# A change to a kernel

A Trainium2 kernel in Tile. Each change is traced through the code before it is run; then its result is given, and at the end why.

## The inputs

From the reference program:

~~~python
D_MODEL = 1024
BATCH = 1
SEQ = 256
DEPTH = 2
GRID_W = 64
CTX_LEN = 256
RET_HEADS = 4
RET_HD = 128
RET_W = RET_HEADS * RET_HD
RET_CHUNK = 128
RET_GN_EPS = 1e-5
NA_HEADS = 8
NA_HD = 64
NA_W = NA_HEADS * NA_HD
NA_KR_MAX = 8
NA_KC = 16
MIX_W = RET_W + NA_W
IN_W = 4 * RET_W + 3 * NA_W
RWKV_HD = 64
RWKV_HEADS = D_MODEL // RWKV_HD
DECAY_LORA = 64
AAA_LORA = 64
GATE_LORA = 160
RWKV_GN_EPS = 64e-5
FFN_HIDDEN = 2816
N_EXPERTS = 8
TOP_K = 2
EXPERT_HIDDEN = 3584
N_EVEN = (DEPTH + 1) // 2
N_ODD = DEPTH // 2
ROPE_BASE = 10000.0
NORM_EPS = 1e-6
F32 = jnp.float32
kernel_name = 'hybrid_retention_natten_rwkv7_moe_dit'
~~~

The reference program's inputs, by name, type and shape:

~~~text
x: float32 [1, 256, 1024]
c: float32 [1, 1024]
ctx: float32 [1, 256, 1024]
c_ctx: float32 [1024]
ada_w: float32 [2, 1024, 6144]
ada_b: float32 [2, 6144]
norm_mix_w: float32 [2, 1024]
norm_ffn_w: float32 [2, 1024]
ev_w_in: float32 [1, 1024, 3584]
ev_ret_decay_f: float32 [1, 4]
ev_ret_decay_b: float32 [1, 4]
ev_ret_gn_w: float32 [1, 512]
ev_na_qn_w: float32 [1, 64]
ev_na_kn_w: float32 [1, 64]
ev_na_rpb: float32 [1, 8, 15, 31]
ev_w_out: float32 [1, 1024, 1024]
ev_ffn_w13: float32 [1, 1024, 5632]
ev_ffn_w2: float32 [1, 2816, 1024]
od_mu: float32 [1, 6, 1024]
od_w_rkv: float32 [1, 3, 1024, 1024]
od_w0: float32 [1, 2, 1024]
od_w1: float32 [1, 2, 1024, 64]
od_w2: float32 [1, 2, 64, 1024]
od_a0: float32 [1, 2, 1024]
od_a1: float32 [1, 2, 1024, 64]
od_a2: float32 [1, 2, 64, 1024]
od_g1: float32 [1, 1024, 160]
od_g2: float32 [1, 160, 1024]
od_k_k: float32 [1, 1024]
od_k_a: float32 [1, 1024]
od_r_k: float32 [1, 1024]
od_ln_w: float32 [1, 1024]
od_ln_b: float32 [1, 1024]
od_w_o: float32 [1, 1024, 1024]
od_router: float32 [1, 1024, 8]
od_moe_w13: float32 [1, 8, 1024, 7168]
od_moe_w2: float32 [1, 8, 3584, 1024]
~~~

## The kernel

This version passes the check below. Parts that the changes do not touch are left out, as marked.

~~~python
from contextlib import ExitStack
import concourse.bass as bass
import concourse.tile as tile
from concourse import mybir
from concourse._compat import with_exitstack
F32 = mybir.dt.float32
F32R = mybir.dt.float32r
BF16 = mybir.dt.bfloat16
I32 = mybir.dt.int32
AF = mybir.ActivationFunctionType
ALU = mybir.AluOpType
AX = mybir.AxisListType
PSUM = bass.MemoryType.PSUM
D = 1024
KC = 8
ADA_PE = (4, 5, 6)
NTOK = 512
LAT = 256
FFC = 22
NE = 8
EH = 3584
# ... lines 22 to 28 stand in the diff
VOFF, NV = {}, 0
for _n, _w in _VCOLS:
    VOFF[_n] = NV
    NV += _w
_CCOLS = [("ident", 128), ("blkones", 128), ("iota", 128), ("tri", 128), ("mask", 256), ("reset", 512),
          ("tokcol", 8)]
COFF, NC_A = {}, 0
# ... lines 36 to 43 left out
class Plan:
    def __init__(self, bufs):
        self.bufs, self.units, self.count = bufs, [], {}
        self.written, self.readers, self.users = {}, {}, {}
    def new(self, tag):
        n = self.count[tag] = self.count.get(tag, -1) + 1
        return tag, n
    def add(self, eng, cost, fn, r=(), w=(), mb=0, after=()):
# ... lines 52 to 62 left out
        for x in (*r, *w):
            if x[0] in self.bufs:
                assert self.count[x[0]] - x[1] < self.bufs[x[0]], x
                old = x[1] - self.bufs[x[0]]
                while old >= 0 and (x[0], old) not in self.users:
# ... lines 68 to 70 left out
        self.units.append((eng, cost, fn, deps - {i, None}, mb))
    def run(self):
        units = self.units
        n = len(units)
        after = [[] for _ in range(n)]
        for i, x in enumerate(units):
            for j in x[3]:
                after[j].append(i)
# ... lines 79 to 85 left out
        at, start, on = [0.0] * n, [0.0] * n, [None] * n
# ... lines 87 to 99 left out
        for _ in range(n):
# ... lines 101 to 135 left out
def body(ctx: ExitStack, tc: tile.TileContext, A, out, dbg=None):
    nc = tc.nc
    V, S, G, T = nc.vector, nc.scalar, nc.gpsimd, nc.tensor
    cp = ctx.enter_context(tc.tile_pool(name="cp", bufs=1))
# ... lines 140 to 145 left out
    ps = ctx.enter_context(tc.tile_pool(name="ps", bufs=8, space=PSUM))
    def bank(name="bank"):
        return ps.tile([128, 512], F32, tag="bank", name=name)
# ... lines 149 to 170 left out
    ident = ccol("ident")
# ... lines 172 to 181 left out
    xs = [cp.tile([128, KC, LAT], F32, name="xl"), cp.tile([128, KC, LAT], F32, name="xc")]
    def load_raw(ap, n=2048):
        raw = wq.get("rp", wq["p"]).tile([128, 2048], F32, tag="raw", name="raw", bufs=wq["raw"])
        nc.sync.dma_start(raw[:, :n], ap)
        return raw
    def split(src, shape, tag, eng=None, bufs=None, pool=None, n=None):
# ... lines 188 to 196 left out
        T.matmul(dst, ah, bh, start=start, stop=False)
        T.matmul(dst, ah, bl, start=False, stop=False)
        T.matmul(dst, al, bh, start=False, stop=stop)
# ... lines 200 to 207 left out
    def ws_split(raw, j, kn=KC, eng=None):
# ... lines 209 to 244 left out
        raw = load_raw(A["ada"][l, b])
# ... lines 246 to 255 left out
        raw = load_raw(A["adac"][i]).rearrange("p (k m) -> p k m", k=KC)
# ... lines 257 to 279 left out
    def rms_rstd(pool, n, b=None):
# ... lines 281 to 284 left out
        rs = pool.tile([128, NTOK], F32, tag="rs", name="rs", bufs=1)
# ... lines 286 to 288 left out
    def norm_mod(pool, l, which, n, hf=None, ssq=None, lo_eng=None, each=None):
        rs = rms_rstd(pool, n, ssq)
# ... lines 291 to 296 left out
        for k in range(KC):
# ... lines 298 to 301 left out
            if hf is None:
                f = pool.tile([128, NTOK], F32, tag="tmp", name="nf", bufs=5)
                dst = [f[:, s * LAT:(s + 1) * LAT] for s in range(ns)]
            else:
                dst = hf(k)
# ... lines 307 to 328 left out
    with tc.tile_pool(name="st", bufs=1) as wq["rp"]:
# ... lines 330 to 342 left out
        raw = load_raw(A["w_rq"][0])
# ... lines 344 to 348 left out
    at = ExitStack()
# ... lines 350 to 387 left out
    def ev_nqk(which):
# ... lines 389 to 404 left out
        two = []
        return f
    def tm_linear(name, dst, between=None):
        banks = [bank("tm") for _ in range(4)]
        for kh in range(2):
# ... lines 410 to 445 left out
        S.activation(e1, dc[0], AF.Exp, scale=lg[:, h:h + 1])
        S.activation(e2, dc[1], AF.Exp, scale=lg[:, 4 + h:5 + h])
# ... lines 448 to 514 left out
        S.activation(f, yt, AF.Copy, scale=vcol("gnw", h))
    mf, live = {}, []
# ... lines 517 to 585 left out
    def residual(l, gate, n, ssq=None):
# ... lines 587 to 601 left out
    ws_linear(wblocks("w_outa", 0, 2), lambda k: mix[k], NTOK, residual(0, 2, NTOK), per_block=4, kn=4,
              between=att_tick)
# ... lines 604 to 614 left out
    for gi, gk in enumerate((8, 8, 6)):
        hid = []
# ... lines 617 to 639 left out
    NP, NG = 2, 4
# ... lines 641 to 672 left out
    def mixed(s, k, n, tag, bufs, pool, eng=None):
# ... lines 674 to 681 left out
    def k_outer(ap, s, nm, n):
        raw = load_raw(ap, nm * 1024)
        ws = [split(raw[:, j * 1024:(j + 1) * 1024].rearrange("p (k m) -> p k m", k=KC), [128, KC, 128], "w",
# ... lines 685 to 696 left out
    def ev_k(m, b):
# ... lines 698 to 702 left out
        S.activation(kr, b, AF.Copy, scale=vcol("k_k", m))
        S.activation(sq, kr, AF.Square)
        def rest():
            b2 = bank("kss")
            T.matmul(b2, blkones, sq, start=True, stop=True)
            V.tensor_scalar(sq, b2, 1e-24, None, op0=ALU.max)
            S.activation(sq, sq, AF.Ln, scale=65536.0)
            tc.keep_in_program_order(S.activation(sq, sq, AF.Exp, scale=-0.5, bias=eps6[:, 3:4]))
            V.scalar_tensor_tensor(kr, kr, -1.0, sq, op0=ALU.mult, op1=ALU.mult)
# ... lines 712 to 715 left out
    for b in range(2):
        raw = load_raw(A["wk"][b])
        ws4 += [ws_split(raw, j) for j in range(2)]
    kb = [bank("kb") for _ in range(4)]
    xk = []
    def k_chunk(k):
        x2 = xx[:, k].rearrange("p (s t) -> p s t", s=2)
        G.tensor_add(x2, hpad[:, k, :, 0:LAT], hpad[:, k, :, 2:LAT + 2])
        V.scalar_tensor_tensor(x2, x2, 0.5, hv[k], op0=ALU.mult, op1=ALU.subtract)
        xk.append(mixed(1, k, NTOK, "xa", 8, pp, eng=V))
# ... lines 726 to 730 left out
    late.extend([ev_later(m, kb[m]) for m in range(4)])
    ws_linear(wblocks("wk", 2, 4), lambda k: xk[k], NTOK, lambda m, b: ev_later(4 + m, b))
    b, = k_outer(A["lora1"][0], 3, 1, NTOK)
# ... lines 734 to 737 left out
    b, = k_outer(A["lora1"][1], 4, 1, NTOK)
    S.copy(lora[:, 1], b)
    nc.scalar.dma_start(dlora, lora)
    xr = [mixed(0, k, LAT, "xr", 8, hpp) for k in range(KC)]
    rts = [xs[1][:, p] for p in range(KC)]
    xv = []
    def next_xv():
        if len(xv) < KC:
            xv.append(mixed(2, len(xv), NTOK, "xa", 8, pp))
    ws_linear(wblocks("wr", 0, NG), lambda k: xr[k], LAT, lambda m, b: S.copy(rts[m], b[:, :LAT]) and None, between=next_xv)
    flush_late()
    bs = k_outer(A["g1"], 5, 2, LAT)
# ... lines 750 to 752 left out
    ph.close()
    wps.close()
    open_weights(2, 2, reuse_waits="tile")
    rw = ExitStack()
    rw.enter_context(tc.manual_schedule())
    gp_ = rw.enter_context(tc.tile_pool(name="gp", bufs=1, reuse_waits="tile"))
# ... lines 759 to 765 stand in the diff
    pieces = [(p, z) for p in range(KC) for z in range(2)]
    ch3 = lambda a: a.rearrange("p (c t) -> p c t", t=CH)
    og = xs[1]
    MAP = dict(lo=("rp", [128, 2, NTOK], 1), lo2=("rp", [128, 2, 128], 2), sa=("rp", [128, 2, NTOK], 2), Y=("rp", [128, 2, NTOK], 2), Lc=("rp", [128, NTOK], 2),
               X0=("rp", [128, NTOK], 2), PR=("rp", [128, LAT], 2), BK=("rp", [128, 8, 2, CH], 2),
               XR=("rp", [128, 1280], 3), bon=("rp", [128, LAT], 2), SK=("rp", [128, 4, 2, CH], 2),
               TK=("rp", [128, 8, 128], 1), vf=("rp", [128, 2, NP, 64], 2),
               Lt=("gp", [128, 8, NP, CH], 1), Ld=("gp", [128, 2, 8, NP, CH], 1), Lo=("gp", [128, 8, NP, 32], 2),
               un=("gp", [128, 32, 32], 1), um=("gp", [128, 32, 32], 1), ut=("gp", [128, 256], 1),
               wt=("gp", [128, 512], 1),
               UV=("bp", [128, 2, 4, 2, 128], 2), Sd=("bp", [128, NP * 64], 3), rec=("bp", [128, 2, W_LAT + 128], 3), X=("bp", [128, NP * 128], 2),
               ro=("ro", [128, 4, 512], 1), mu=("ro", [128, 3, 2, NP, 2], 1),
               lnt=("bp", [128, 2, NP, 2, 64], 1), vt=("bp", [128, 2, 2, NP, 64], 1),
               Yo=("ro", [128, 2, KC, 2, 64], 1),
# ... lines 780 to 786 stand in the diff
               bp3=("ps", [128, 512], 2), bg=("ps", [128, 512], 1), bxu=("ps", [128, 512], 2),
               bsn=("ps", [128, 512], 2), by=("ps", [128, 512], 1))
    pl_ = Plan({k: v[2] for k, v in MAP.items()})
    u, new = pl_.add, pl_.new
# ... lines 791 to 797 stand in the diff
        if k not in slots:
            pl = {"rp": rp, "gp": gp_, "wp": wq["p"], "ps": ps}.get(pool) or pools[pool]
            slots[k] = pl.tile(shape, F32R if b[0] in SPLIT else F32, tag="bank" if pool == "ps" else SAME.get(b[0], f"{b[0]}{k[1]}"),
                               name=f"{b[0]}{k[1]}", **({} if pool == "ps" else {"bufs": 1}))
        return slots[k]
    def values(g):
        raw = new("raw")
        u("SP", .1, lambda: nc.sync.dma_start(t(raw), A["wv"][g]), w=[raw], mb=1)
        wh, wl = [new("wh"), new("wh")], [new("wl"), new("wl")]
        for i in range(2):
            src = lambda i=i: t(raw)[:, i * 1024:(i + 1) * 1024].rearrange("p (k m) -> p k m", k=4)
            u("ACT", .95, lambda i=i, src=src: S.copy(t(wh[i]), src()), r=[raw], w=[wh[i]])
            u(either(1.1), 0, lambda e, i=i, src=src: VG[e].tensor_sub(t(wl[i]), src(), t(wh[i]).bitcast(F32)), r=[raw, wh[i]],
              w=[wl[i]])
        for t2 in range(2):
            b = new("bg")
            def unit(i, tt, t2=t2, b=b):
                o = (2 * t2 + tt) * 128
                for k in range(4):
                    mm3(t(b)[:, tt * 256:(tt + 1) * 256], xv[4 * i + k][0][:, o:o + 128], xv[4 * i + k][1][:, o:o + 128],
                        t(wh[i])[:, k], t(wl[i])[:, k], i == 0 and k == 0 and tt == 0, i == 1 and k == 3 and tt == 1)
            def out(tt, f, b=b):
                S.copy(t(f), t(b)[:, tt * 256:(tt + 1) * 256].rearrange("p (a h i) -> p h a i", h=2, a=NP))
            for i in range(2):
                for tt in range(2):
                    u("PE", 1.4, lambda i=i, tt=tt, f=unit: f(i, tt), r=[wh[i], wl[i], ("xv",)], w=[b])
# ... lines 824 to 831 left out
    def decays(i, d):
# ... lines 833 to 836 left out
        if z == 0:
            lo2s[p] = new("lo2")
            u("SP", .1, lambda lo2=lo2s[p]: nc.sync.dma_start(
                t(lo2), A["lora2"].rearrange("p (a d) -> p a d", a=2)[:, :, p * 128:(p + 1) * 128]), w=[lo2s[p]], mb=.13)
        lo2 = lo2s[p]
        for j in range(2):
# ... lines 843 to 845 left out
            u("ACT", .6, lambda j=j, b=b: S.activation(t(sa)[:, j], t(b), AF.Tanh, scale=.5,
                                                       bias=hb[:, j * 16 + z * 8 + p:j * 16 + z * 8 + p + 1]), w=[b, (*sa, j)])
        u({"ACT": .45, "POOL": 1.0}, 0, lambda e: (S.activation(t(sa)[:, 0], t(sa)[:, 0], AF.Copy, scale=.5, bias=.5) if e == "ACT" else
                   VG[e].tensor_scalar(t(sa)[:, 0], t(sa)[:, 0], .5, .5, op0=ALU.mult, op1=ALU.add)), w=[sg])
# ... lines 850 to 853 left out
        u("DVE", .62, lambda: V.tensor_tensor_scan(t(Lc), ccol("reset"), t(sa)[:, 0], 0.0, op0=ALU.mult, op1=ALU.add),
          r=[sg], w=[Lc])
        for j, x in enumerate((X0, al)):
            u("ACT", .6, lambda j=j, x=x: S.activation(t(X0) if j == 0 else t(sa)[:, 1], t(sa)[:, 1], AF.Identity,
                                                       scale=bka[:, j, p:p + 1], bias=bka[:, 2 + j, p:p + 1]),
# ... lines 859 to 897 left out
            u("DVE", .4, lambda: V.scalar_tensor_tensor(t(bon), t(bon), vcol("r_k", p), rts[p], op0=ALU.mult,
                                                        op1=ALU.mult), r=[("rts", p)], w=[(*bon, 0), (*bon, 1)])
    def products(i, d):
# ... lines 901 to 911 left out
        dst = lambda: t(Lt)[:, :, pl] if z == 0 else t(Ld)[:, 1, :, pl]
# ... lines 913 to 925 left out
            u("DVE", .35, lambda h=h, bv=bv: V.tensor_mul(XAv(XR)[HR[1 - h], 0:4, h], bv()[HR[1 - h], :, 0],
                                                         mk(0, HR[1 - h], 4)), w=[b, (*XR, 1 - h, h, 0)])
            u("DVE", .35, lambda h=h, bv=bv: V.tensor_mul(t(SK)[:, :, h], bv()[:, :, 1], mk(1, slice(0, 128), 4)),
              w=[b, (*SK, h)])
# ... lines 930 to 942 left out
                u("DVE", .35, lambda h=h, v=v: V.tensor_mul(XAv(XR)[HR[1 - h], 4:8, h], v()[HR[1 - h]],
                                                           mk(0, HR[1 - h], 4)), w=[b, (*XR, 1 - h, h, 1)])
# ... lines 945 to 984 left out
    def solve(g):
# ... lines 986 to 1004 left out
            u({"DVE": c, "POOL": 2 * c}, 0, lambda e, n=n, s=s, tv=tv: VG[e].tensor_mul(
                tv(), t(un)[:, s + 1:, s:s + 1].to_broadcast([128, n, s + 1]),
                t(um)[:, s:s + 1, :s + 1].to_broadcast([128, n, s + 1])), r=[un, um], w=[ut])
            u({"DVE": c, "POOL": 2 * c}, 0, lambda e, s=s, tv=tv: VG[e].tensor_add(t(um)[:, s + 1:, :s + 1], t(um)[:, s + 1:, :s + 1], tv()), r=[ut],
              w=[um])
# ... lines 1010 to 1019 left out
        for z in range(2):
# ... lines 1021 to 1034 left out
            def second(z=z, b2=b2):
                for c in range(8):
                    for pl in range(NP):
                        o = (c * NP + pl) * 32
                        for h in range(2):
                            rhs = Mt[r2[h], 0, c, pl, 32:64] if z == 0 else M[r1[h], 1, c, pl, 0:32]
                            T.matmul(t(b2)[rb[z][h], o:o + 32], t(wt)[ra[z][h], o:o + 32], rhs, start=True, stop=True)
            u("PE", 1.05, second, r=[*ms, ("Mt", 0), ("Mt", 1), (*wt, z)], w=[b2])
            def back(z=z, b2=b2):
                for h in range(2):
                    dst = cl(Mt[r1[h], 0])[:, :, 32:64] if z == 0 else cl(M[r2[h], 1])[:, :, 0:32]
# ... lines 1046 to 1060 left out
    YO = ("Yo", 0)
    def recurrence(g):
        gp = slice(g * NP, (g + 1) * NP)
        direct = g == NG - 1
        UVs = {}
        def load_v(seg):
            UV = UVs[seg] = new("UV")
# ... lines 1068 to 1072 left out
        for n in range(8):
# ... lines 1074 to 1106 left out
            for z in range(2):
                oi, nx = ([(*UVs[1 - k // 4], "own", k, z, h) for h in range(2)] if k < 8 else None for k in (n, n + 1))
                src = [(*rec, z), *[(*UV, "V", z, h) for h in range(2)], *oi]
# ... lines 1110 to 1173 left out
            if seg == 0:
                for z in range(2):
                    def take_y(z=z, yb=yb, n=n, ci=ci):
                        q = HR[ci[z] % 2]
                        yv = t(YO)[q, ci[z] // 2, gp].rearrange("p a h i -> p h a i")
                        src = t(yb)[q, :256].rearrange("p (h a i) -> p h a i", h=2, a=NP)
# ... lines 1180 to 1190 left out
    def readout(g):
        gp = slice(g * NP, (g + 1) * NP)
# ... lines 1193 to 1205 left out
        def gate():
# ... lines 1207 to 1220 left out
        ys = lambda k: t(YO)[:, k, gp].rearrange("p a h i -> p (a h) i")
        mk = lambda j, k: t(mu)[:, j, k].rearrange("p a h -> p (a h)")
        for k in range(2):
            u("DVE", .35, lambda k=k: V.tensor_reduce(mk(0, k), ys(k), axis=AX.X, op=ALU.add),
              r=[("Yc", g, 2 * k), ("Yc", g, 2 * k + 1)], w=[(*mu, 0)])
        u("DVE", .08, lambda: V.tensor_scalar(fl(t(mu)[:, 0]), fl(t(mu)[:, 0]), 1.0 / 64, None, op0=ALU.mult), w=[(*mu, 0)])
        for k in range(2):
            u("DVE", .35, lambda k=k: V.tensor_sub(
                t4(yn)[:, k].rearrange("p a h i -> p (a h) i"), ys(k),
                mk(0, k).rearrange("p (a b) -> p a b", b=1).to_broadcast([128, n8, 64])), r=[(*mu, 0)], w=[yn])
        u("ACT", .52, lambda: S.activation(y3(t4(y2)), y3(t4(yn)), AF.Square), r=[yn], w=[y2])
        u("DVE", .62, lambda: V.tensor_reduce(fl(t(mu)[:, 1]), y3(t4(y2)), axis=AX.X, op=ALU.add), r=[y2], w=[(*mu, 1)])
        u("DVE", .08, lambda: V.tensor_scalar(fl(t(mu)[:, 2]), fl(t(mu)[:, 1]), 1.0 / 64, 64e-5, op0=ALU.mult, op1=ALU.add),
          r=[(*mu, 1)], w=[(*mu, 2)])
        u("POOL", 1.6, lambda: rsqrt_small(fl(t(mu)[:, 2])), w=[(*mu, 2)])
        u("DVE", .62, lambda: V.tensor_mul(
            yw(t4(yn)), yw(t4(yn)), t(lnt)[:, 0].rearrange("p b h i -> p (b h i)").rearrange(
                "p (a w) -> p a w", a=1).to_broadcast([128, 2, W])), r=[lnt, y2], w=[yn])
        u("DVE", .62, lambda: V.tensor_mul(y3(t4(yn)), y3(t4(yn)), col(t(mu)[:, 2])), r=[(*mu, 2)], w=[yn])
# ... lines 1240 to 1245 left out
        def turn():
            for pl in range(NP):
                for k in range(2):
                    o = pl * LAT + k * 128
                    T.transpose(t(tb)[:, o:o + 128], t4(yn)[:, k, pl].rearrange("p h i -> p (h i)"), ident)
        u("PE", .8, turn, r=[yn], w=[tb])
        u("DVE", .62, lambda: V.tensor_mul(og[:, gp].rearrange("p a t -> p (a t)"), t(tb), tg(gs)), r=[gs],
          w=[tb, *[("rts", p) for p in range(g * NP, g * NP + NP)]])
    ts = ExitStack()
    ogi = {}
    x0 = xs[0]
# ... lines 1257 to 1270 left out
    def cut_rest():
        pr.close()
        pools["tp"] = ts.enter_context(tc.tile_pool(name="tp", bufs=1, reuse_waits="tile"))
    def tail():
        wb, wbl, LD = new("wbh"), new("wbl"), new("Ld")
# ... lines 1276 to 1279 left out
            u("DVE", .35, lambda: V.scalar_tensor_tensor(x0[:, m], t(b)[:, :LAT], mcol[1, 0][:, 16 + m:17 + m], x0[:, m],
                                                         op0=ALU.mult, op1=ALU.add), w=[b, ("x", m)])
        rwt, rs = new("rw"), new("rs")
        b0 = new("bg")
        def shift():
            for k in range(KC):
                T.matmul(t(b0)[:, :NE], sh[:, k:k + 1].to_broadcast([128, 128]), rt[:, k], start=(k == 0), stop=(k == KC - 1))
        u("PE", 1.8, shift, r=[TP], w=[b0])
        u("ACT", .1, lambda: S.copy(shl, t(b0)[:, :NE]), w=[b0, ("shl",)])
        for j in range(4):
            for i in range(2):
# ... lines 1291 to 1293 left out
                u("SP", .1, lambda j=j, i=i, tw=tw: nc.sync.dma_start(tw().rearrange("p k c -> p (k c)"),
                                                                       A["wo"][j][:, i * 1024:i * 1024 + 1024]),
                  r=[TP], w=[raw], mb=.52)
                h, l = new("wah"), new("wal")
                split_to(lambda h=h: t(h), lambda l=l: t(l), lambda tw=tw: tw()[:, :6], h, l, .85, [raw])
                split_to(lambda m=m: t(wb)[:, m], lambda m=m: t(wbl)[:, m], lambda tw=tw: tw()[:, 6:],
                         (*wb, m), (*wbl, m), .35, [raw])
# ... lines 1301 to 1309 left out
        for m in range(KC):
            b = new("bp3")
            def rest(m=m, b=b):
                for k in range(2):
                    mm3(t(b)[:, :LAT], t(wb)[:, m, k], t(wbl)[:, m, k], t(ogi[6 + k][0]), t(ogi[6 + k][1]), k == 0, k == 1)
            u("PE", .66, rest, r=[(*wb, m), (*wbl, m), *ogi[6], *ogi[7]], w=[b])
            residual_add(m, b)
            sq, yx = ssa if m == 0 else (*UN, m % 2), (*UN, 2 + m % 2)
            u("ACT", .3, lambda m=m, yx=yx: S.activation(tu(yx), x0[:, m], AF.Copy, scale=al[:, m:m + 1]), r=[("x", m)],
              w=[yx])
            u("ACT", .3, lambda m=m, sq=sq: S.activation(tu(sq), x0[:, m], AF.Square), r=[("x", m)], w=[sq])
            if m:
                u(either(.35), 0, lambda e, sq=sq: VG[e].tensor_add(t(ssa), t(ssa), tu(sq)), r=[sq], w=[ssa])
            def turn(m=m, yx=yx):
                for k in range(2):
                    T.transpose(t(yb[2 * k + m // 4])[:, m % 4 * 128:m % 4 * 128 + 128], tu(yx)[:, k * 128:k * 128 + 128],
                                ident)
            def logits(m=m, yx=yx):
                for k in range(2):
                    T.matmul(t(lg)[:, k * NE:k * NE + NE], tu(yx)[:, k * 128:k * 128 + 128], rt[:, m],
                             start=m == k == 0, stop=m == KC - 1 and k == 1)
            u("PE", .25, turn, r=[yx], w=[yb[m // 4], yb[2 + m // 4]])
            u("PE", .43, logits, r=[yx], w=[lg])
        u(None, 0, open_expert_weights, after=[k for k, v in MAP.items() if v[0] == "tp"], w=[("wp",)])
        sb = new("bg")
        def sums():
            for k in range(2):
                T.matmul(t(sb)[:, k:k + 1], t(ssa)[:, k * 128:k * 128 + 128], ones[:, 0:1], start=True, stop=True)
        u("PE", .43, sums, r=[ssa], w=[sb])
# ... lines 1339 to 1354 stand in the diff
        sv = lambda: t(same)[:, :128].rearrange("p (k e f) -> p k e f", k=2, e=NE)
        def pairs(i):
            a = rw_(0).rearrange("p k (e f) -> p k e f", f=1) if i else rw_(0).rearrange("p k (f e) -> p k f e", f=1)
            return a.to_broadcast([128, 2, NE, NE])
        lows = low.rearrange("p (k e) f -> p k e f", k=1).to_broadcast([128, 2, NE, NE])
        for k in range(2):
            u("DVE", .09, lambda k=k: V.scalar_tensor_tensor(
                rw_(0)[:, k], t(lg)[:, k * NE:k * NE + NE], t(rs)[:, 0, k:k + 1], shl, op0=ALU.mult, op1=ALU.add),
              r=[("shl",), (*rs, 0)], w=[lg, (*rwt, 0)])
        u("DVE", .2, lambda: V.tensor_tensor(sv(), pairs(0), pairs(1), op=ALU.is_equal), r=[(*rwt, 0)], w=[same])
        u("DVE", .2, lambda: V.tensor_tensor(mv(0), pairs(0), pairs(1), op=ALU.is_gt), r=[(*rwt, 0)], w=[(*more, 0)])
        u("DVE", .2, lambda: V.tensor_mul(mv(1), sv(), lows), r=[same], w=[(*more, 1)])
        u("DVE", .35, lambda: V.tensor_reduce(rw_(1).rearrange("p k e -> p (k e)"), tu(more).rearrange(
            "p (a b) -> p a b", b=2 * NE), axis=AX.X, op=ALU.add), r=[(*more, 0), (*more, 1)], w=[(*rwt, 1)])
        rb, ib = new("bg"), new("wt")
        before = lambda i: t(ib).bitcast(BF16)[:, i * 128:i * 128 + 128]
        selb = lambda i: t(ib).bitcast(BF16)[:, 256 + i * NE:256 + i * NE + NE]
        u("POOL", .3, lambda: G.tensor_copy(before(0), ccol("tri")), r=[TP], w=[(*ib, 0)])
        u("POOL", .3, lambda: G.tensor_copy(before(1), ones), r=[TP], w=[(*ib, 1)])
        def ranks():
            for k in range(3):
                for v in range(min(k + 1, 2)):
                    T.matmul(t(rb)[:, k * NE:k * NE + NE], before(v != k), selb(v), start=(v == 0),
                             stop=(v == min(k, 1)))
        chosen = lambda dst: V.tensor_scalar(dst, rw_(1).rearrange("p k e -> p (k e)"), 1.5, None, op0=ALU.is_lt)
        u("DVE", .08, lambda: chosen(t(ib).bitcast(BF16)[:, 256:256 + 2 * NE]), r=[(*rwt, 1)], w=[(*ib, 2)])
        u("DVE", .08, lambda: chosen(t(sel).rearrange("p k e -> p (k e)")), r=[(*rwt, 1)], w=[sel])
        u("PE", .5, ranks, r=[(*ib, i) for i in range(3)], w=[rb])
        u("DVE", .09, lambda: V.tensor_copy(t(rank).rearrange("p t e -> p (t e)"), t(rb)[:, :2 * NE]), w=[rb, rank])
        u("DVE", .09, lambda: V.tensor_copy(t(cnt)[:, :NE], t(rb)[:, 2 * NE:3 * NE]), w=[rb, cnt])
        u("DVE", .09, lambda: V.tensor_reduce(t(cnt)[:, NE:], t(cnt)[:, :NE], axis=AX.X, op=ALU.max), w=[cnt])
        u("DVE", .09, lambda: V.tensor_copy(cnti, t(cnt)), w=[cnt])
        b3 = lambda a: a.rearrange("p (a b) -> p a b", b=1).to_broadcast([128, 2, NE])
        R = [(*rs, 1)]
        def small(fn, eng="DVE", r=(), w=()):
            u(eng, .09, fn, r=r, w=[*R, *w])
        small(lambda: V.tensor_reduce(rv(1), rw_(0), axis=AX.X, op=ALU.max), r=[(*rwt, 0)])
        small(lambda: V.tensor_sub(rw_(2), rw_(0), b3(rv(1))), r=[(*rwt, 0)])
        small(lambda: S.activation(rw_(3), rw_(2), AF.Exp), "ACT")
        small(lambda: V.tensor_mul(rw_(4), rw_(3), t(sel)), r=[sel])
# ... lines 1395 to 1413 stand in the diff
    def ring_load(i):
        nc.sync.dma_start(ring[i // 2 % (RING // 2)][:, i % 2], order[i % len(order)])
    def to_experts():
        bs.close()
        add_ring(wps.enter_context(tc.tile_pool(name="wr", bufs=1, side="right", reuse_waits="tile")), RAWS)
    def open_expert_weights():
        ts.close()
        add_ring(wps.enter_context(tc.tile_pool(name="ws", bufs=1, side="right", reuse_waits="tile")), RAWS2)
    def switch():
        wps.close()
        pa.close()
        pools["ro"] = wps.enter_context(tc.tile_pool(name="ro", bufs=1, side="right", reuse_waits="tile"))
        pools["bp"] = bs.enter_context(tc.tile_pool(name="bp", bufs=1, side="right", reuse_waits="tile"))
# ... lines 1427 to 1435 left out
    ds = [{} for _ in pieces]
# ... lines 1437 to 1454 left out
      after=[k for k, v in MAP.items() if v[0] == "bp"])
    load_early = lambda a, b, r, w=(): [u("SP", .1, lambda i=i: ring_load(i), r=r, w=[("early", i), *w], mb=1) for i in range(a, b)]
    load_early(0, RAWS, [MQ])
    tail()
    load_early(RAWS, RAWS + RAWS2, [("wp",)])
    pl_.run()
    rw.close()
    l1.close()
# ... lines 1463 to 1489 stand in the diff
        first = 128 * blk
        base = blk * len(order)
        if blk:
            V.tensor_scalar(rank, rank, float(-first), None, op0=ALU.add)
        def slots(dst, t, e, n):
            V.tensor_scalar(dst, ccol("iota", 0, n).rearrange("p (a s) -> p a s", a=1).to_broadcast([128, dst.shape[1], n]),
                            rank[:, t, e:e + 1], sel[:, t, e:e + 1], op0=ALU.is_equal, op1=ALU.mult)
# ... lines 1497 to 1513 stand in the diff
                    dst = x[:, m].rearrange("p e s -> p (e s)")
                    if k:
                        S.activation(dst, src, AF.Identity, bias=sh[:, m:m + 1])
# ... lines 1517 to 1551 stand in the diff
            h, lo = wcut[cuts[0] % NW]
            S.copy(h, src)
# ... lines 1554 to 1612 stand in the diff
                if x >= 2:
# ... lines 1614 to 1630 stand in the diff
                                       op0=ALU.mult, op1=ALU.add)
        loaded = RING
# ... lines 1633 to 1695 stand in the diff
        experts(1)
    me.close()
    wps.close()
def _consts():
    import numpy as np
    f = np.float32
# ... lines 1702 to 1705 left out
    put("ident", np.eye(128, dtype=f))
# ... lines 1707 to 1718 left out
    for i in range(128):
        base, r = i // 64 * 64, i % 64
        if r < 32:
            perm[base + r + 32, i] = -1.0
        else:
            perm[base + r - 32, i] = 1.0
# ... lines 1725 to 1739 left out
def prep(inp):
# ... lines 1741 to 1748 left out
    o["ada"] = C(g["ada_w"].transpose(0, 2, 1).reshape(2, 24, 2, 128, D).transpose(0, 1, 3, 2, 4).reshape(2, 24, 128, 2048))
# ... lines 1750 to 1752 left out
    two = lambda v: np.concatenate([v, v])[:, None]
    bc = lambda v: np.broadcast_to(v, (128, 4))
    o["lower"] = C(np.broadcast_to((np.arange(NE)[None] < np.arange(NE)[:, None]).astype(f).reshape(NE * NE), (128, NE * NE)))
    parts = [col(g["ada_b"][0]), col(g["ada_b"][1]), col(g["norm_mix_w"][0]), col(g["norm_mix_w"][1]),
# ... lines 1757 to 1761 left out
    def ws(w, pb=2):
# ... lines 1763 to 1782 left out
    ro = qr[None] - qr[:, None] + 7
# ... lines 1784 to 1800 left out
    m13 = g["od_moe_w13"][0].reshape(NE, 2, 4, 128, 2, 14, 256)
# ... lines 1802 to 1804 left out
def kernel(**inputs):
# ... lines 1806 to 1810 left out
    A = {n: nc.dram_tensor("in_" + n, a.shape, mybir.dt.from_np(a.dtype), kind="ExternalInput").ap()
# ... lines 1812 to 1816 left out
    got = np.asarray(r.results[0]["out_0"])
    return np.ascontiguousarray(got.transpose(2, 1, 0).reshape(1, LAT, D))
~~~

## The check

Each version is built for the chip and then run in the instruction-level simulator with its race detector on. The run must end, and the outputs must be finite and agree with the reference within bounds. A version can fail by a data race, a semaphore race, a deadlock, NaN or inf, wrong values, a read of memory that it has not written, or a refusal by the build. The simulator fills memory that was never written with NaN and refuses most reads of bytes that still belong to an earlier tile. Tile gives a tile its slot at its first write; tiles of one tag take their slots in the order in which the code first writes them, while other ready work may be reordered; a deadlock over slots is found when the kernel is built.

## Change 1, to the kernel above

~~~diff
--- before.py
+++ after.py
@@ -22,7 +22,7 @@
 CH = 64
 DECAY_C = 0.6065306597126334
 LN2 = 0.6931471805599453
-RAWS, RAWS2, RAWS3 = 8, 4, 2
+RAWS, RAWS2 = 8, 4
 _VCOLS = [("ada_b0", 48), ("ada_b1", 48), ("nmw0", 8), ("nmw1", 8), ("nfw0", 8), ("nfw1", 8),
           ("gnw", 4), ("qnw", 1), ("knw", 1), ("mu", 48), ("w0", 16), ("a0", 16), ("k_k", 8), ("k_a", 8),
           ("r_k", 8), ("decf", 4), ("decb", 4)]
@@ -759,7 +759,7 @@
     bs, pr = ExitStack(), ExitStack()
     rp = pr.enter_context(tc.tile_pool(name="rp", bufs=1, reuse_waits="tile"))
     pools = {}
-    SPLIT = ("wh", "wl", "ogh", "ogl", "wah", "wal", "wbh", "wbl", "hth", "htl")
+    SPLIT = ("wh", "wl", "ogh", "ogl", "wah", "wal", "wbh", "wbl", "xs1")
     M = gp_.tile([128, 2, 8, NP, CH], F32, name="M")
     Mt = gp_.tile([128, 2, 8, NP, CH], F32, name="Mt")
     PC = q1.tile([128, 2, 8, KC], F32, name="PC")
@@ -780,7 +780,7 @@
                ogh=("tp", [128, LAT], KC), ogl=("tp", [128, LAT], KC), wo=("tp", [128, KC, 128], 2),
                wah=("tp", [128, 6, 128], 2), wal=("tp", [128, 6, 128], 2), wbh=("tp", [128, KC, 2, 128], 1),
                wbl=("tp", [128, KC, 2, 128], 1), ssa=("gp", [128, LAT], 1),
-               hth=("ro", [128, 2, D], 1), htl=("ro", [128, 2, D], 1), rw=("gp", [128, 5, 2, NE], 1),
+               ht=("ro", [128, 2, D], 1), xs1=("ro", [128, 2, KC, 128], 1), rw=("gp", [128, 5, 2, NE], 1),
                rs=("gp", [128, 4, 2], 1), sel=("ro", [128, 2, NE], 1), gate=("ro", [128, 2, NE], 1),
                rank=("ro", [128, 2, NE], 1), cnt=("ro", [128, NE + 1], 1),
                raw=("wp", [128, 2048], wq["raw"]), wh=("wp", [128, 4, 256], wq["w"]), wl=("wp", [128, 4, 256], wq["w"]),
@@ -791,7 +791,7 @@
     slots = {}
     VG = {"DVE": V, "POOL": G}
     either = lambda c: {"DVE": c, "POOL": 2 * c}
-    SAME = {"hth": "Yo0", "htl": "ro0"}
+    SAME = {"ht": "Yo0", "xs1": "ro0"}
     def t(b):
         pool, shape, n = MAP[b[0]]
         k = b[0], b[1] % n
@@ -1339,16 +1339,13 @@
         rv = lambda i: t(rs)[:, i]
         u("DVE", .08, lambda: V.tensor_scalar(rv(0), t(sb)[:, 0:2], 1.0 / D, 1e-6, op0=ALU.mult, op1=ALU.add), w=[sb, (*rs, 0)])
         u("POOL", .8, lambda: rsqrt_small(rv(0)), w=[(*rs, 0)])
-        hth, htl = new("hth"), new("htl")
+        ht = new("ht")
         sel, gate, rank, cnt = (new(n) for n in ("sel", "gate", "rank", "cnt"))
         for k in range(2):
             for half in range(2):
                 b, c = yb[2 * k + half], slice(half * 512, half * 512 + 512)
-                u("ACT", .5, lambda k=k, b=b, c=c: S.activation(t(hth)[:, k, c], t(b), AF.Copy, scale=t(rs)[:, 0, k:k + 1]),
-                  r=[(*rs, 0)], w=[b, (*hth, k, half)])
-                u("DVE", .65, lambda k=k, b=b, c=c: V.scalar_tensor_tensor(
-                    t(htl)[:, k, c], t(b), t(rs)[:, 0, k:k + 1], t(hth)[:, k, c].bitcast(F32), op0=ALU.mult,
-                    op1=ALU.subtract), r=[(*rs, 0), (*hth, k, half)] + ([sel] if k else []), w=[b, (*htl, k, half)])
+                u("ACT", .5, lambda k=k, b=b, c=c: S.activation(t(ht)[:, k, c], t(b), AF.Copy, scale=t(rs)[:, 0, k:k + 1]),
+                  r=[(*rs, 0)], w=[b, (*ht, k, half)])
         rw_ = lambda i: t(rwt)[:, i]
         more, same = (*UN, 0), new("ut")
         mv = lambda i: tu(more).rearrange("p (k e i f) -> p k e i f", k=2, e=NE, i=2)[:, :, :, i]
@@ -1395,19 +1392,27 @@
         small(lambda: V.tensor_reduce(rv(2), rw_(4), axis=AX.X, op=ALU.add))
         small(lambda: V.reciprocal(rv(3), rv(2)))
         small(lambda: V.tensor_mul(t(gate), rw_(4), b3(rv(3))), w=[gate])
-        got.extend(t_ for t_ in (hth, htl, sel, gate, rank))
+        got.extend(t_ for t_ in (ht, sel, gate, rank))
     got = []
     MQ = ("mq",)
     PAIRS = 7
-    order = []
-    for n in range(NE * PAIRS + 1):
-        if n < NE * PAIRS:
-            e, j = n // PAIRS, n % PAIRS * 2
-            order += [A["m13"][e, j + c, kh] for kh in range(2) for c in range(2)]
-        if n:
-            e, j = (n - 1) // PAIRS, (n - 1) % PAIRS * 2
-            order += [A["m2"][e, j + c] for c in range(2)]
-    ring, RING = [], RAWS + RAWS2 + RAWS3
+    GROUPS = [(g, g + NE // 2) for g in range(NE // 2)]
+    NP_ = NE * PAIRS
+    def where(n):
+        g, r = n // (2 * PAIRS), n % (2 * PAIRS)
+        return g, r % 2, GROUPS[g][r % 2], r // 2
+    order, up_at, down_at, used = [], [], [], []
+    for n in range(NP_ + 2):
+        if n < NP_:
+            _, _, e, j = where(n)
+            up_at.append(len(order))
+            order += [A["m13"][e, 2 * j + c, kh] for kh in range(2) for c in range(2)]
+        if n >= 2:
+            _, _, e, j = where(n - 2)
+            down_at.append(len(order))
+            order += [A["m2"][e, 2 * j + c] for c in range(2)]
+        used.append(len(order))
+    ring, RING = [], RAWS + RAWS2
     def add_ring(pool, n):
         for i in range(n // 2):
             ring.append(pool.tile([128, 2, 2048], F32, name=f"ring{len(ring)}"))
@@ -1463,27 +1468,23 @@
     me = ExitStack()
     me.enter_context(tc.manual_schedule())
     mp = me.enter_context(tc.tile_pool(name="mp", bufs=1))
-    hth, htl, sel, gate, rank = (t(x) for x in got)
-    add_ring(mp, RAWS3)
-    for i in range(RING - RAWS3, RING):
-        ring_load(i)
-    NP_ = NE * PAIRS
+    ht, sel, gate, rank = (t(x) for x in got)
     HALF = [slice(0, 64), slice(64, 128)]
-    gu = [bank(f"gu{i}") for i in range(3)]
-    hT = [bank("hT0"), bank("hT1")]
-    ye = [bank("ye0"), bank("ye1")]
-    misc = bank("misc")
-    xg = [og.rearrange("p k (i e s) -> p k i e s", i=2, e=2)[:, :, i] for i in range(2)]
-    hid = [mp.tile([128, 2, 128], F32, name=f"hid{i}") for i in range(2)]
-    xs_ = [mp.tile([128, KC, 128], F32R, name=f"xs{k}") for k in range(2)]
-    oh0 = mp.tile([128, 2, 2, 64], F32R, name="oh0")
-    oh = mp.tile([128, 2, 2, 64], F32R, name="oh")
-    ohT = [mp.tile([128, LAT], F32R, name=f"ohT{i}") for i in range(2)]
-    gsl = [mp.tile([128, 1], F32, name=f"gsl{i}") for i in range(2)]
-    es = [[mp.tile([128, 256], F32, name=f"es{i}{c}") for c in range(2)] for i in range(2)]
-    hids = [mp.tile([128, 4, 128], F32R, name=f"hids{k}") for k in range(2)]
-    ysp = [[mp.tile([128, 512], F32R, name=f"ys{o}{k}") for k in range(2)] for o in range(2)]
-    NW = 3
+    gu = [bank(f"gu{c}") for c in range(2)]
+    ye = [[bank(f"ye{s}{o}") for o in range(2)] for s in range(2)]
+    hT, misc = bank("hT"), bank("misc")
+    xg = [og.rearrange("p k (i s c) -> p k i s c", i=2, s=2)[:, :, i] for i in range(2)]
+    hid = [mp.tile([128, 2, 128], F32, name=f"hid{s}") for s in range(2)]
+    xs1 = t(new("xs1"))
+    xs_ = [[mp.tile([128, KC, 128], F32R, name=f"xs{k}") for k in range(2)], [xs1[:, k] for k in range(2)]]
+    oh0 = mp.tile([128, 2, 2, 64], F32, name="oh0")
+    oh = [mp.tile([128, 2, 2, 64], F32, name=f"ohd{s}") for s in range(2)]
+    ohT = [mp.tile([128, LAT], F32, name=f"ohT{s}") for s in range(2)]
+    gsl = [mp.tile([128, 1], F32, name=f"gsl{s}") for s in range(2)]
+    es = [mp.tile([128, 256], F32, name=f"es{c}") for c in range(2)]
+    hids = [[mp.tile([128, 4, 128], F32R, name=f"hids{s}{k}") for k in range(2)] for s in range(2)]
+    ys = [[mp.tile([128, 512], F32, name=f"ys{s}{o}") for o in range(2)] for s in range(2)]
+    NW = 4
     wcut = [[mp.tile([128, 2, 512], F32R, name=f"w{p}{i}") for p in "hl"] for i in range(NW)]
     more, cuts = [None] * NE, [0]
     def experts(blk):
@@ -1497,17 +1498,15 @@
         def rows_of(dst, oh, n, q):
             for k in range(2):
                 m = 2 * q + k
-                for i in range(2):
-                    for t in range(2):
-                        T.matmul(dst[:, k * n:(k + 1) * n], (hth, htl)[i][:, t, m * 128:(m + 1) * 128], oh(t),
-                                 start=(i == t == 0), stop=(i == t == 1))
-        def gather0(e):
-            x = xg[e // 2 % 2]
-            for k in range(2):
                 for t in range(2):
-                    slots(oh0[:, t, k:k + 1], t, e + k, 64)
+                    T.matmul(dst[:, k * n:(k + 1) * n], ht[:, t, m * 128:(m + 1) * 128], oh(t), start=(t == 0), stop=(t == 1))
+        def gather0(g):
+            x = xg[g % 2]
+            for s in range(2):
+                for t in range(2):
+                    slots(oh0[:, t, s:s + 1], t, GROUPS[g][s], 64)
             for q in range(4):
-                b = (misc, hT[1])[q % 2] if e == 0 else misc
+                b = (misc, hT)[q % 2] if g == 0 else misc
                 rows_of(b, lambda t: oh0[:, t].rearrange("p e s -> p (e s)"), 128, q)
                 for k in range(2):
                     m, src = 2 * q + k, b[:, k * 128:(k + 1) * 128]
@@ -1517,35 +1516,34 @@
                     else:
                         V.tensor_scalar(dst, src, sh[:, m:m + 1], None, op0=ALU.add)
                 yield
-        def gather1(e):
+        def gather1(n):
+            g, s, e, _ = where(n)
             for t in range(2):
-                slots(oh[:, t].rearrange("p (a c) s -> p a (c s)", a=1), t, e, 128)
-            x = xg[e // 2 % 2][:, :, e % 2]
-            S.copy(xs_[0][:, :, :64], x)
-            V.tensor_sub(xs_[1][:, :, :64], x, xs_[0][:, :, :64].bitcast(F32))
+                slots(oh[s][:, t].rearrange("p (a c) s -> p a (c s)", a=1), t, e, 128)
+            x, (h, l) = xg[g % 2][:, :, s], xs_[s]
+            S.copy(h[:, :, :64], x)
+            V.tensor_sub(l[:, :, :64], x, h[:, :, :64].bitcast(F32))
             for q in range(4):
-                rows_of(misc[:, q * 128:(q + 1) * 128], lambda t: oh[:, t, 1], 64, q)
+                rows_of(misc[:, q * 128:(q + 1) * 128], lambda t: oh[s][:, t, 1], 64, q)
             for i in range(2):
-                x = es[e % 2][i].rearrange("p (k s) -> p k s", k=4)
+                x = es[i].rearrange("p (k s) -> p k s", k=4)
                 V.tensor_tensor(x, misc[:, i * 256:i * 256 + 256].rearrange("p (k s) -> p k s", k=4),
                                 sh[:, i * 4:i * 4 + 4].rearrange("p (k s) -> p k s", s=1).to_broadcast([128, 4, 64]), op=ALU.add)
-                d = [xs_[p][:, i * 4:i * 4 + 4, 64:] for p in range(2)]
+                d = [p[:, i * 4:i * 4 + 4, 64:] for p in (h, l)]
                 S.copy(d[0], x)
                 V.tensor_sub(d[1], x, d[0].bitcast(F32))
-        def prepare(e, split=False):
-            ohf = oh.bitcast(F32)
+        def prepare(n, split=False):
+            _, s, e, _ = where(n)
             if not split:
                 for t in range(2):
-                    slots(oh[:, t], t, e, 64)
-            v = lambda t: ohf[:, t].rearrange("p c s -> p (c s)")
+                    slots(oh[s][:, t], t, e, 64)
+            v = lambda t: oh[s][:, t].rearrange("p c s -> p (c s)")
             for t in range(2):
                 T.transpose(misc[:, t * 128:(t + 1) * 128], v(t), ident)
             for t in range(2):
                 T.matmul(misc[:, 256:257], v(t), gate[:, t, e:e + 1], start=(t == 0), stop=(t == 1))
-            S.copy(ohT[e % 2], misc[:, :LAT])
-            V.tensor_copy(gsl[e % 2], misc[:, 256:257])
-        def slot_of(n):
-            return (0 if n == 0 else 4 + 6 * (n - 1)), 8 + 6 * n if n < NP_ - 1 else 4 + 6 * n
+            S.copy(ohT[s], misc[:, :LAT])
+            V.tensor_copy(gsl[s], misc[:, 256:257])
         def raw(i):
             return ring[(base + i) // 2 % (RING // 2)][:, (base + i) % 2]
         def cut(src):
@@ -1554,59 +1552,55 @@
             (G if cuts[0] % 6 == 3 else V).tensor_sub(lo, src, h.bitcast(F32))
             cuts[0] += 1
             return h, lo
-        def gated(s, g):
-            S.activation(s, g[:, :256], AF.Silu)
-            V.tensor_mul(s, s, g[:, 256:])
-        def up(n, between=lambda: None):
-            e = n // PAIRS
-            g, w, x = gu[n % 2], slot_of(n)[0], xg[e // 2 % 2][:, :, e % 2]
+        def gated(c, g):
+            S.activation(es[c], g[:, :256], AF.Silu)
+            V.tensor_mul(es[c], es[c], g[:, 256:])
+        def gates(n, split):
+            for c in range(2 if split else 1):
+                gated(c, gu[c if split else n % 2])
+        def up(n):
+            g, s, e, _ = where(n)
+            w, x = up_at[n], xg[g % 2][:, :, s]
             for k in range(KC):
-                if k == 4:
-                    between()
                 for c in range(2):
-                    T.matmul(g[HALF[c]], x[:, k], raw(w + k // 4 * 2 + c)[:, k % 4 * 512:k % 4 * 512 + 512], start=(k == 0),
+                    T.matmul(gu[s][HALF[c]], x[:, k], raw(w + k // 4 * 2 + c)[:, k % 4 * 512:k % 4 * 512 + 512], start=(k == 0),
                              stop=(k == KC - 1))
-            gated(es[n % 2][0], g)
-        def up_split(n, between=lambda: None):
-            w = slot_of(n)[0]
+            gates(n, False)
+        def up_split(n):
+            w, x = up_at[n], xs_[n % 2]
             for k in range(KC):
-                if k == 4:
-                    between()
                 ws = cut(ring[(base + w + k // 4 * 2) // 2 % (RING // 2)][:, :, k % 4 * 512:k % 4 * 512 + 512])
-                for i, (x, part) in enumerate(((0, 0), (0, 1), (1, 0))):
+                for i, (h, part) in enumerate(((0, 0), (0, 1), (1, 0))):
                     for c in range(2):
-                        T.matmul(gu[c], xs_[x][:, k], ws[part][:, c], start=(k == i == 0), stop=(k == KC - 1 and i == 2))
+                        T.matmul(gu[c], x[h][:, k], ws[part][:, c], start=(k == i == 0), stop=(k == KC - 1 and i == 2))
         def turn(n):
             for i in range(2):
-                T.transpose(hT[0][:, i * 128:(i + 1) * 128], es[n % 2][0][:, i * 128:(i + 1) * 128], ident)
-            S.copy(hid[n % 2], hT[0][:, :256].rearrange("p (a s) -> p a s", a=2))
+                T.transpose(hT[:, i * 128:(i + 1) * 128], es[0][:, i * 128:(i + 1) * 128], ident)
+            S.copy(hid[n % 2], hT[:, :256].rearrange("p (a s) -> p a s", a=2))
         def turn_split(n):
             for c in range(2):
                 for i in range(2):
-                    T.transpose(hT[c][:, i * 128:(i + 1) * 128], es[n % 2][c][:, i * 128:(i + 1) * 128], ident)
-                src = hT[c][:, :256].rearrange("p (a s) -> p a s", a=2)
-                d = [h[:, 2 * c:2 * c + 2] for h in hids]
-                S.copy(d[0], src)
-                V.tensor_sub(d[1], src, d[0].bitcast(F32))
-        def out_of(e, o):
-            y, g = ye[o], gsl[e % 2]
-            S.activation(ysp[o][0], y, AF.Copy, scale=g)
-            V.scalar_tensor_tensor(ysp[o][1], y, g, ysp[o][0].bitcast(F32), op0=ALU.mult, op1=ALU.subtract)
+                    T.transpose(hT[:, (2 * c + i) * 128:(2 * c + i + 1) * 128], es[c][:, i * 128:(i + 1) * 128], ident)
+            h, l = hids[n % 2]
+            src = hT.rearrange("p (a s) -> p a s", a=4)
+            S.copy(h, src)
+            V.tensor_sub(l, src, h.bitcast(F32))
+        def out_of(n, o):
+            S.activation(ys[n % 2][o], ye[n % 2][o], AF.Copy, scale=gsl[n % 2])
         def down(n):
-            e, j = n // PAIRS, n % PAIRS
-            h, w = hid[n % 2], slot_of(n)[1]
+            _, s, e, j = where(n)
             for c in range(2):
                 for i in range(2):
                     for o in range(2):
-                        T.matmul(ye[0][HALF[o]], h[:, i, c * 64:c * 64 + 64],
-                                 raw(w + c)[:, i * 1024 + o * 512:i * 1024 + o * 512 + 512], start=(j == c == i == 0),
+                        T.matmul(ye[s][0][HALF[o]], hid[s][:, i, c * 64:c * 64 + 64],
+                                 raw(down_at[n] + c)[:, i * 1024 + o * 512:i * 1024 + o * 512 + 512], start=(j == c == i == 0),
                                  stop=(j == PAIRS - 1 and c == i == 1))
             if j == PAIRS - 1:
-                out_of(e, 0)
+                out_of(n, 0)
         def down_split(n, between=lambda: None):
-            e, j = n // PAIRS, n % PAIRS
-            w = slot_of(n)[1]
-            piece = lambda x: cut(raw(w + x // 2)[:, x % 2 * 1024:x % 2 * 1024 + 1024].rearrange("p (o m) -> p o m", o=2))
+            _, s, e, j = where(n)
+            piece = lambda x: cut(raw(down_at[n] + x // 2)[:, x % 2 * 1024:x % 2 * 1024 + 1024].rearrange(
+                "p (o m) -> p o m", o=2))
             ws = [piece(x) for x in range(2)]
             between()
             for x in range(4):
@@ -1614,17 +1608,15 @@
                     ws.append(piece(x))
                 for p, (h, part) in enumerate(((0, 0), (0, 1), (1, 0))):
                     for o in range(2):
-                        T.matmul(ye[o], hids[h][:, x], ws[x][part][:, o], start=(j == x == p == 0),
+                        T.matmul(ye[s][o], hids[s][h][:, x], ws[x][part][:, o], start=(j == x == p == 0),
                                  stop=(j == PAIRS - 1 and x == 3 and p == 2))
             if j == PAIRS - 1:
                 for o in range(2):
-                    out_of(e, o)
-        def scatter(e, q, split=False, last=False):
-            dst = ((misc, hT[1]), (gu[0], gu[1]), (gu[2], hT[0]))[q % 3 if last else 0]
-            for k in range(2):
-                for i in range(2):
-                    y, r = (ysp[i][k], slice(0, 128)) if split else (ysp[0][k], HALF[i])
-                    T.matmul(dst[i][:, :LAT], y[r, q * 128:(q + 1) * 128], ohT[e % 2][r], start=(k == 0), stop=(k == 1))
+                    out_of(n, o)
+        def scatter(g, s, q, split, dst):
+            for i in range(2):
+                y, r = (ys[s][i], slice(0, 128)) if split else (ys[s][0], HALF[i])
+                T.matmul(dst[i][:, :LAT], y[r, q * 128:(q + 1) * 128], ohT[s][r], start=True, stop=True)
             for i in range(2):
                 m = q + 4 * i
                 V.scalar_tensor_tensor(x0[:, m], dst[i][:, :LAT], mcol[1, 0][:, 40 + m:41 + m], x0[:, m],
@@ -1633,63 +1625,73 @@
         if blk:
             for i in range(RING):
                 ring_load(base + i)
-        def second(e):
+        def second(n):
+            e = where(n)[2]
             if more[e] is None:
                 more[e] = nc.values_load(cnti[0:1, e:e + 1], min_val=0, max_val=256)
             return tc.If(more[e] > first + 64)
-        def either_way(e, one, two):
-            with second(e) as c:
-                two()
+        def either_way(n, fn):
+            with second(n) as c:
+                fn(True)
             with c.Else():
-                one()
-        def gates(n):
-            for c in range(2):
-                gated(es[n % 2][c], gu[c])
-        def begin(n):
-            up_split(n)
-            gates(n)
+                fn(False)
+        def whole(n):
+            def fn(split):
+                if where(n)[3] == 3:
+                    prepare(n, split)
+                if split:
+                    up_split(n)
+                    down_split(n - 2, lambda: gates(n, True))
+                    turn_split(n)
+                else:
+                    up(n)
+                    down(n - 2)
+                    turn(n)
+            either_way(n, fn)
+        def first_of(n):
+            def fn(split):
+                if split:
+                    up_split(n)
+                    gates(n, True)
+                else:
+                    up(n)
+            either_way(n, fn)
+            if n >= 2:
+                either_way(n - 2, lambda split: (down_split if split else down)(n - 2))
+            either_way(n, lambda split: (turn_split if split else turn)(n))
+        def scatters(g, s, last=False):
+            def fn(split):
+                for q in range(4):
+                    dst = (gu, (misc, hT), ye[0])[q % (3 if last else 2)]
+                    scatter(g, s, q, split, dst)
+                    if last:
+                        nc.sync.dma_start(out[:, q:q + 5:4], x0[:, q:q + 5:4])
+            either_way(2 * PAIRS * g + s, fn)
         for _ in gather0(0):
             pass
         parts = iter(())
-        with second(0):
-            gather1(0)
-        either_way(0, lambda: up(0), lambda: begin(0))
-        for n in range(NP_):
-            e, j = n // PAIRS, n % PAIRS
-            if j < PAIRS - 1:
-                def one():
-                    if j == 2:
-                        prepare(e)
-                    up(n + 1, lambda: turn(n))
-                    down(n)
-                def two():
-                    if j == 2:
-                        prepare(e, True)
-                    up_split(n + 1, lambda: turn_split(n))
-                    down_split(n, lambda: gates(n + 1))
-                either_way(e, one, two)
+        for s in range(2):
+            with second(s):
+                gather1(s)
+        for n in range(NP_ + 2):
+            if n < NP_:
+                g, s, e, j = where(n)
+                if 1 < n + 1 < NP_ and not where(n + 1)[3]:
+                    with second(n + 1):
+                        gather1(n + 1)
+                (whole if j else first_of)(n)
             else:
-                if e + 1 < NE:
-                    with second(e + 1):
-                        gather1(e + 1)
-                either_way(e, lambda: turn(n), lambda: turn_split(n))
-                if e + 1 < NE:
-                    either_way(e + 1, lambda: up(n + 1), lambda: begin(n + 1))
-                either_way(e, lambda: down(n), lambda: down_split(n))
-            for _ in range(6):
-                if loaded < len(order):
-                    ring_load(base + loaded)
-                    loaded += 1
-            if e and j < 4:
-                either_way(e - 1, lambda: scatter(e - 1, j), lambda: scatter(e - 1, j, True))
-            if e % 2 and e + 1 < NE and j == 1:
-                parts = gather0(e + 1)
-            next(parts, None)
-        def ends(split):
-            for q in range(4):
-                scatter(NE - 1, q, split, True)
-                nc.sync.dma_start(out[:, q:q + 5:4], x0[:, q:q + 5:4])
-        either_way(NE - 1, lambda: ends(False), lambda: ends(True))
+                either_way(n - 2, lambda split: (down_split if split else down)(n - 2))
+                scatters(len(GROUPS) - 1, n - NP_, n > NP_)
+            while loaded < min(len(order), RING + used[n]):
+                ring_load(base + loaded)
+                loaded += 1
+            if n < NP_:
+                if g and j == 1:
+                    scatters(g - 1, s)
+                if s and j == 1 and g + 1 < len(GROUPS):
+                    parts = gather0(g + 1)
+                next(parts, None)
     experts(0)
     cv = nc.values_load(cnti[0:1, NE:NE + 1], min_val=0, max_val=256)
     with tc.If(cv > 128):
~~~

### Trace

1. Hunks in order.
 - RAWS3 goes, so RING becomes 8+4=12.
 - SPLIT drops hth/htl and gains xs1. MAP gets ht and xs1 in "ro"; SAME ties them to tags Yo0 and ro0.
 - The tail writes one F32 ht instead of an F32R pair.
 - order, up_at, down_at and used encode two interleaved experts per group.
 - Banks become gu×2, ye×2×2, hT and misc. The mp tiles are doubled per s, and wcut has NW=4.
 - gather, prepare, up, down, turn and scatter are reindexed. The main loop runs 58 steps with down lagging by two.

2. Shapes on shared tags. Yo is [128,2,KC,2,64] = 2048 words, and ht [128,2,1024] = 2048. ro is [128,4,512] = 2048, and xs1 [128,2,8,128] = 2048. Both fit exactly. The mp pool before: ring 16, hid 2, xs 8, oh0+oh 2, ohT 2, es 4, hids 4, ysp 8, wcut 24 = 70 KiB plus gsl. After: hid 2, xs 8, oh0 1, oh 2, ohT 2, es 2, hids 8, ys 8, wcut 32 = 65 KiB plus gsl. Space shrinks.

3. Is ht written while Yo is still live, or xs1 while ro is? ht's units read (*rs,0), which follows `sums` over ssa, which needs every x0[:, m]. Those need the readout results, so Yo's readers come first. xs1 is made after `pl_.run()` and first written in gather1. Its pool "ro" hangs on wps, closed only at the end, so `rw.close()` does not free it. The tag's release wait belongs to Tile. Closed.

4. Banks: 2+4+1+1=8 against bufs=8. `gu` had a third bank, used before only in the last scatter; that place now takes `ye[0]`. The last scatter is at n=57, with `scatters(3, 1, True)`. ye[0] was last read by out_of for n=54, run at step 56. Free by then.

5. Operand dtypes. rows_of multiplies ht (F32) by oh0/oh (F32); both sides changed together. prepare uses oh[s] F32 with gate F32 and with ident. scatter uses ys F32 with ohT F32. up_split uses xs_ with wcut, both F32R, and xs1 is F32R through SPLIT. hids are F32R with wcut. No mixed pair appears. `tensor_tensor` in gather1 has one PSUM input (misc) and sh in SBUF, within the PSUM page's limit of one PSUM tensor input for a VectorE instruction.

6. where(n): n=0 → g0,s0,e0,j0; n=1 → e4,j0; n=2 → e0,j1; n=13 → s1,e4,j6; n=14 → g1,s0,e1,j0; n=55 → g3,s1,e7,j6. Each group has 14 steps, so n%2 equals s everywhere, and `gu[n % 2]`, `hid[n % 2]` and `ys[n % 2]` agree with [s].

7. Ring counts. up_at = 0, 4, 8, 14, ...; down_at[0]=12, down_at[1]=18; used = 4, 8, 14, 20, ... Twelve entries are loaded early. Step 0 consumes 0–3 and then loads to 16; step 1 consumes 4–7 and loads to 20; step 2 uses 8–13, all present, and loads to 26; step 3 uses 14–19. Loading i below 12+used[n] overwrites i-12, below used[n], already consumed in code order. In the middle each step adds 6. At the end used[57]=336=len(order). Every offset is even, so the pair view in up_split matches the two c parts. For blk 1, base=336 and 12 entries are loaded again first. No stale or missing weight.

8. Does down(n-2) meet the right hidden tile? At step 2, whole(2) runs up(2), down(0), turn(2): down reads hid[0] from turn(0), then turn(2) replaces it. At step 14, first_of gives up(14), down(12) under expert 4-0=e0's own condition (`either_way(n - 2`), then turn(14). In whole, n and n-2 are the same expert, so one condition serves both. Correct.

9. es is now shared. up(n) fills es[0] and turn(n) drains it within the same step. In the split form of `whole`, gates run inside down_split before turn_split; in `first_of` they run right after up_split. No live value is lost.

10. xs_[s] and oh[s]. gather1(14) at step 13 overwrites xs_[0], last read by up_split(12). gather1(15) at step 14 overwrites xs_[1], last read by up_split(13). oh[s] in the split case is made at the group's start and read at j=3; the other expert has its own copy. gather1(0) and gather1(1) run up front, and the test `1 < n + 1` skips repeating them.

11. xg. gather0(1) starts after step 3 and advances at steps 3, 4, 5, 6; first use is gather1(14) at step 13. gather0(2), from step 17, overwrites xg[0], whose last reader is step 12. Complete and unclobbered. misc and hT are each filled and drained within one call.

12. Scatter timing. ys[0] for group 0 is written in down(12) at step 14 and scattered at step 16 (j=1). gsl/ohT are replaced at j=3, step 20. For s=1 the steps are 15, 17 and 21. The final group scatters at 56 and 57. Each expert scatters exactly once, all four q. The output DMA comes only with n=57, after s=0 is added.

13. PSUM groups. down writes ye[s][0] in two 64-partition halves, each starting at j==c==i==0; the PSUM page makes the zero region bank × quadrants written, so the halves are independent. Interleaved experts use different banks. The non-split scatter uses row halves 0–63 and 64–127, but dst[0] and dst[1] are different banks, so the row-tile collision that page describes does not arise. turn_split packs four transposes in hT; the flags clear bits, not data. Each misc group in gather1 finishes before the next starts.

14. Conditions. `second` caches more[e] and is always entered at top level before the branch, in order 0, 4, 1, 5, ...; experts(1) reuses the values as before. wcut rotates over four pairs. A down_split holds two cut pairs ahead and cuts the third after using ws[0]; no pair still needed is taken. ye[s][1] and ys[s][1] are written and read only in split paths, except ye[0] as scatter target, which is written before its read.

15. Values: ht and oh in full F32 lose nothing against the former split sum. Non-split ys rows hold half o, and ohT repeats the 64 slots in both halves, as `slots(oh[s][:, t], t, e, 64)` writes two copies. The maths agrees.

16. Forecast: no fault found. The riskiest new access is the lagging down(n-2) against a ring of only 12; `while loaded < min(len(order), RING + used[n])` closes it. xs1's late first write in a conditional block, on a tag of the older pool, is the remaining uncertainty.

Verdict before the run: it passes the check (chance of passing: 83 in 100).

### Result

The version passed the check. It also gave the right result on a Trainium2 chip.

## Why change 1 passed

A near version deadlocked:

~~~text
DeadlockException: Deadlock detected!
Tile oh0_11192 (needed by I-11256, BassTileConditionalBlock from kernel.py::1674) is waiting for a slot of tag 'oh0' (without tag= or offset=, a tile's tag is its name) of pool 'mp' (bufs=1); all of that tag's slots are held by oh0_11191.
If the tiles on a line above must be live at the same time, raise bufs= for their tag or give some of them another tag.
  line 1816, in kernel: with tile.TileContext(nc) as tc:
~~~

From that version to this one:

~~~diff
--- before.py
+++ after.py
@@ -1476,8 +1476,8 @@
     xg = [og.rearrange("p k (i s c) -> p k i s c", i=2, s=2)[:, :, i] for i in range(2)]
     hid = [mp.tile([128, 2, 128], F32, name=f"hid{s}") for s in range(2)]
-    xs1 = mp.tile([128, 2, KC, 128], F32R, name="xs1")
+    xs1 = t(new("xs1"))
     xs_ = [[mp.tile([128, KC, 128], F32R, name=f"xs{k}") for k in range(2)], [xs1[:, k] for k in range(2)]]
     oh0 = mp.tile([128, 2, 2, 64], F32, name="oh0")
-    oh = [mp.tile([128, 2, 2, 64], F32, name=f"oh{s}") for s in range(2)]
+    oh = [mp.tile([128, 2, 2, 64], F32, name=f"ohd{s}") for s in range(2)]
     ohT = [mp.tile([128, LAT], F32, name=f"ohT{s}") for s in range(2)]
     gsl = [mp.tile([128, 1], F32, name=f"gsl{s}") for s in range(2)]
@@ -1485,5 +1485,5 @@
     hids = [[mp.tile([128, 4, 128], F32R, name=f"hids{s}{k}") for k in range(2)] for s in range(2)]
     ys = [[mp.tile([128, 512], F32, name=f"ys{s}{o}") for o in range(2)] for s in range(2)]
-    NW = 3
+    NW = 4
     wcut = [[mp.tile([128, 2, 512], F32R, name=f"w{p}{i}") for p in "hl"] for i in range(NW)]
     more, cuts = [None] * NE, [0]
~~~

The easiest place to break was a tile name. The change makes three one-hot tiles in pool `mp`, opened with `bufs=1`: `oh0` for `gather0`, and one per expert, named `name=f"ohd{s}"`. The message gives the rule: a tile without tag= or offset= takes its name as its tag. The near version wrote `name=f"oh{s}"`, so at s=0 the name was `oh0` again, and two tiles shared one slot.

The message says `oh0_11192` waits while `oh0_11191` holds the slot, needed by a conditional block. By creation order the holder is likely the `gather0` tile and the waiter `oh[0]`. `gather0(0)` writes the first; the block that waits, at line 1674, is by the hunk's line numbers `with second(s)` around `gather1(s)`, whose `slots(oh[s]...` writes the second. The first is written again from step 3 on, when `parts = gather0(g + 1)` runs, so it cannot be released before that block. The names `ohd0` and `ohd1` give each tile its own tag. The change of NW does not bear on that message.

The trace in hindsight. The forecast was right, but no step compared tile names, so the nearest danger stayed unseen: step 10 took it that "the other expert has its own copy", and step 16 named the ring as riskiest. Step 7, the ring count, recounts correctly and carries most of the pass. Step 1 is false in "The mp tiles are doubled per s": only `oh` and `hids` double in number, `hid`, `ohT`, `gsl` and the four `ys` tiles keep their count, and `es` falls from four tiles to two, as step 2's own sum shows. Step 11 is false in "whose last reader is step 12": `up(13)` reads `xg[0]` for s=1 at step 13, still before step 17. Step 14 is false in "cuts the third after using ws[0]": `if x >= 2:` cuts it after both ws[0] and ws[1]. Step 3 leans partly on left-out lines for the readout before x0. The pass settles the doubt in step 16 over xs1's first write inside a conditional block.

To carry over. When a change turns one tile into a list named by an f-string in a pool with bufs=1, expand every name and compare it with the other tiles of that pool, since an untagged tile's name is its tag.
